# Host-side repacking of the projection weights into contiguous tiles, and a finer-grained start for the first load and the first two channel products

A Trainium2 kernel in raw Bass, reviewed for correctness before it was run.

## The reference

~~~python
import math
import jax, jax.numpy as jnp
from jax import lax
import numpy as np
D_MODEL = 1024
BATCH = 1
SEQ = 512
DEPTH = 1
CHUNK = 64
EPS = 1e-6
SSD_WIDTH = D_MODEL // 2
SSD_HEAD_DIM = 64
SSD_HEADS = SSD_WIDTH // SSD_HEAD_DIM
SSD_GROUPS = 2
SSD_HEADS_PER_GROUP = SSD_HEADS // SSD_GROUPS
SSD_STATE = 128
CONV_WIDTH = 4
SSD_CONV_CH = SSD_WIDTH + 2 * SSD_GROUPS * SSD_STATE
DIFF_WIDTH = D_MODEL - SSD_WIDTH
DIFF_HEADS = 4
DIFF_VDIM = DIFF_WIDTH // DIFF_HEADS
DIFF_QKDIM = DIFF_VDIM // 2
ROPE_DIM = DIFF_QKDIM // 4
ROPE_THETA = 500000.0
Q_BLOCK = 128
QK_COLS = DIFF_HEADS * 2 * DIFF_QKDIM
SPLITS = (SSD_WIDTH,
          SSD_WIDTH + SSD_CONV_CH,
          SSD_WIDTH + SSD_CONV_CH + SSD_HEADS,
          SSD_WIDTH + SSD_CONV_CH + SSD_HEADS + QK_COLS,
          SSD_WIDTH + SSD_CONV_CH + SSD_HEADS + 2 * QK_COLS)
IN_COLS = SPLITS[-1] + DIFF_WIDTH
MIX_WIDTH = SSD_WIDTH + DIFF_WIDTH
PEER_HEADS = 8
N_KEYS = 128
N_EXPERTS = N_KEYS * N_KEYS
PEER_KEY_DIM = 256
PEER_HALF = PEER_KEY_DIM // 2
PEER_TOPK = 16
PEER_TOKEN_BLOCK = 128
kernel_name = "hybrid_ssd_diffattn_peer_block"
def rmsnorm(x, w):
    xf = x.astype(jnp.float32)
    y = xf * lax.rsqrt(jnp.mean(xf * xf, axis=-1, keepdims=True) + EPS)
    return (y * w.astype(jnp.float32)).astype(x.dtype)
def rotary_tables(seq):
    inv = jnp.power(ROPE_THETA, -jnp.arange(0, ROPE_DIM, 2, dtype=jnp.float32) / ROPE_DIM)
    ang = jnp.arange(seq, dtype=jnp.float32)[:, None] * inv[None, :]
    return jnp.cos(ang), jnp.sin(ang)
def partial_rotary(x, cos, sin):
    half = ROPE_DIM // 2
    c = cos[:, None, None, :]
    s = sin[:, None, None, :]
    xf = x.astype(jnp.float32)
    x1, x2, xp = xf[..., :half], xf[..., half:ROPE_DIM], xf[..., ROPE_DIM:]
    out = jnp.concatenate([x1 * c - x2 * s, x1 * s + x2 * c, xp], axis=-1)
    return out.astype(x.dtype)
def causal_depthwise_conv(u, w, b):
    out = lax.conv_general_dilated(
        u, w[:, None, :].astype(u.dtype), window_strides=(1,),
        padding=[(CONV_WIDTH - 1, 0)],
        dimension_numbers=('NWC', 'WIO', 'NWC'),
        feature_group_count=u.shape[-1])
    return out + b.astype(u.dtype)
def ssd_branch(z, xbc, dt_raw, conv_w, conv_b, dt_bias, a_log, d_skip, norm_w):
    f32 = jnp.float32
    b, s, _ = z.shape
    nc = s // CHUNK
    G, HG = SSD_GROUPS, SSD_HEADS_PER_GROUP
    xbc = jax.nn.silu(causal_depthwise_conv(xbc, conv_w, conv_b))
    xs, bm, cm = jnp.split(xbc, [SSD_WIDTH, SSD_WIDTH + G * SSD_STATE], axis=-1)
    xs = xs.reshape(b, nc, CHUNK, G, HG, SSD_HEAD_DIM).astype(f32)
    bm = bm.reshape(b, nc, CHUNK, G, SSD_STATE).astype(f32)
    cm = cm.reshape(b, nc, CHUNK, G, SSD_STATE).astype(f32)
    dt = jax.nn.softplus(dt_raw.astype(f32) + dt_bias.astype(f32)).reshape(b, nc, CHUNK, G, HG)
    a = -jnp.exp(a_log.astype(f32)).reshape(G, HG)
    a_cs = jnp.cumsum(dt * a, axis=2)
    xdt = xs * dt[..., None]
    seg = a_cs[:, :, :, None] - a_cs[:, :, None, :]
    causal = jnp.tril(jnp.ones((CHUNK, CHUNK), dtype=bool))[:, :, None, None]
    decay = jnp.exp(jnp.where(causal, seg, -jnp.inf))
    cb = jnp.einsum('bclgn,bcsgn->bclsg', cm, bm)
    y_diag = jnp.einsum('bclsg,bclsgh,bcsghp->bclghp', cb, decay, xdt)
    decay_to_end = jnp.exp(a_cs[:, :, -1:] - a_cs)
    states = jnp.einsum('bclgn,bclgh,bclghp->bcghpn', bm, decay_to_end, xdt)
    chunk_decay = jnp.exp(a_cs[:, :, -1])
    def step(carry, inp):
        st, dc = inp
        return carry * dc[..., None, None] + st, carry
    init = jnp.zeros_like(states[:, 0])
    _, prev = lax.scan(step, init, (jnp.moveaxis(states, 1, 0), jnp.moveaxis(chunk_decay, 1, 0)))
    prev = jnp.moveaxis(prev, 0, 1)
    y_off = jnp.einsum('bclgn,bcghpn,bclgh->bclghp', cm, prev, jnp.exp(a_cs))
    y = y_diag + y_off + xs * d_skip.astype(f32).reshape(G, HG)[:, :, None]
    y = y.reshape(b, s, SSD_WIDTH)
    y = (y * jax.nn.silu(z.astype(f32))).reshape(b, s, G, SSD_WIDTH // G)
    y = y * lax.rsqrt(jnp.mean(y * y, axis=-1, keepdims=True) + EPS)
    y = y.reshape(b, s, SSD_WIDTH) * norm_w.astype(f32)
    return y.astype(z.dtype)
def diff_attention(q, k, v, qn_w, kn_w, lq1, lk1, lq2, lk2, subln_w, lambda_init, cos, sin):
    f32 = jnp.float32
    b, s, _ = q.shape
    nb = s // Q_BLOCK
    q = q.reshape(b, s, DIFF_HEADS, 2, DIFF_QKDIM)
    k = k.reshape(b, s, DIFF_HEADS, 2, DIFF_QKDIM)
    vf = v.reshape(b, s, DIFF_HEADS, DIFF_VDIM).astype(f32)
    q = partial_rotary(rmsnorm(q, qn_w), cos, sin).astype(f32)
    kf = partial_rotary(rmsnorm(k, kn_w), cos, sin).astype(f32)
    lam = (jnp.exp(jnp.sum(lq1.astype(f32) * lk1.astype(f32)))
           - jnp.exp(jnp.sum(lq2.astype(f32) * lk2.astype(f32))) + lambda_init)
    qb = jnp.moveaxis(q.reshape(b, nb, Q_BLOCK, DIFF_HEADS, 2, DIFF_QKDIM), 1, 0)
    k_chunk = jnp.arange(s) // CHUNK
    scale = DIFF_QKDIM ** -0.5
    def block(args):
        qi, i = args
        q_chunk = (i * Q_BLOCK + jnp.arange(Q_BLOCK)) // CHUNK
        mask = k_chunk[None, :] <= q_chunk[:, None]
        sc = jnp.einsum('bqhjd,bkhjd->bhjqk', qi, kf) * scale
        p = jax.nn.softmax(jnp.where(mask, sc, -jnp.inf), axis=-1)
        attn = p[:, :, 0] - lam * p[:, :, 1]
        return jnp.einsum('bhqk,bkhd->bqhd', attn, vf)
    o = lax.map(block, (qb, jnp.arange(nb)))
    o = jnp.moveaxis(o, 0, 1).reshape(b, s, DIFF_HEADS, DIFF_VDIM)
    o = rmsnorm(o, subln_w) * (1.0 - lambda_init)
    return o.reshape(b, s, DIFF_WIDTH).astype(v.dtype)
def peer_ffn(x, w_q, sub_keys, u, v):
    f32 = jnp.float32
    b, s, d = x.shape
    tb = PEER_TOKEN_BLOCK
    xt = x.reshape((b * s) // tb, tb, d)
    K = PEER_TOPK
    def block(xb):
        q = (xb @ w_q).reshape(tb, PEER_HEADS, 2, PEER_HALF).astype(f32)
        sc = jnp.einsum('thjd,hjnd->thjn', q, sub_keys.astype(f32))
        s_half, i_half = lax.top_k(sc, K)
        cand = (s_half[:, :, 0, :, None] + s_half[:, :, 1, None, :]).reshape(tb, PEER_HEADS, K * K)
        cand_idx = (i_half[:, :, 0, :, None] * N_KEYS + i_half[:, :, 1, None, :]).reshape(tb, PEER_HEADS, K * K)
        top_s, top_pos = lax.top_k(cand, K)
        idx = jnp.take_along_axis(cand_idx, top_pos, axis=-1)
        g = jax.nn.softmax(top_s, axis=-1)
        u_sel = u[idx]
        v_sel = v[idx]
        h = jax.nn.gelu(jnp.einsum('td,thkd->thk', xb, u_sel).astype(f32), approximate=False)
        return jnp.einsum('thk,thkd->td', (g * h).astype(xb.dtype), v_sel)
    out = lax.map(block, xt)
    return out.reshape(b, s, d).astype(x.dtype)
def setup_inputs(seed: int = 0) -> dict:
    key = jax.random.key(seed)
    ks = jax.random.split(key, 24)
    f32 = jnp.float32
    nrm = lambda k, shape, sc: jax.random.normal(k, shape, f32) * sc
    L = DEPTH
    dt0 = jnp.exp(jax.random.uniform(ks[5], (L, SSD_HEADS), f32) * (math.log(0.1) - math.log(0.001)) + math.log(0.001))
    return {
        'x': nrm(ks[0], (BATCH, SEQ, D_MODEL), 1.0),
        'mix_norm_w': 1.0 + nrm(ks[1], (L, D_MODEL), 0.05),
        'w_in': nrm(ks[2], (L, D_MODEL, IN_COLS), D_MODEL ** -0.5),
        'conv_w': nrm(ks[3], (L, CONV_WIDTH, SSD_CONV_CH), CONV_WIDTH ** -0.5),
        'conv_b': nrm(ks[4], (L, SSD_CONV_CH), 0.02),
        'dt_bias': dt0 + jnp.log(-jnp.expm1(-dt0)),
        'a_log': jnp.log(jax.random.uniform(ks[6], (L, SSD_HEADS), f32, 1.0, 16.0)),
        'd_skip': 1.0 + nrm(ks[7], (L, SSD_HEADS), 0.1),
        'ssd_norm_w': 1.0 + nrm(ks[8], (L, SSD_WIDTH), 0.05),
        'q_norm_w': 1.0 + nrm(ks[9], (L, DIFF_QKDIM), 0.05),
        'k_norm_w': 1.0 + nrm(ks[10], (L, DIFF_QKDIM), 0.05),
        'lambda_q1': nrm(ks[11], (L, DIFF_QKDIM), 0.1),
        'lambda_k1': nrm(ks[12], (L, DIFF_QKDIM), 0.1),
        'lambda_q2': nrm(ks[13], (L, DIFF_QKDIM), 0.1),
        'lambda_k2': nrm(ks[14], (L, DIFF_QKDIM), 0.1),
        'subln_w': 1.0 + nrm(ks[15], (L, DIFF_VDIM), 0.05),
        'w_out': nrm(ks[16], (L, MIX_WIDTH, D_MODEL), MIX_WIDTH ** -0.5),
        'ffn_norm_w': 1.0 + nrm(ks[17], (L, D_MODEL), 0.05),
        'peer_w_q': nrm(ks[18], (L, D_MODEL, PEER_HEADS * PEER_KEY_DIM), D_MODEL ** -0.5),
        'peer_sub_keys': nrm(ks[19], (L, PEER_HEADS, 2, N_KEYS, PEER_HALF), PEER_HALF ** -0.5),
        'peer_u': nrm(ks[20], (L, N_EXPERTS, D_MODEL), D_MODEL ** -0.5),
        'peer_v': nrm(ks[21], (L, N_EXPERTS, D_MODEL), 0.5),
    }
def reference(x, mix_norm_w, w_in, conv_w, conv_b, dt_bias, a_log, d_skip, ssd_norm_w,
              q_norm_w, k_norm_w, lambda_q1, lambda_k1, lambda_q2, lambda_k2, subln_w,
              w_out, ffn_norm_w, peer_w_q, peer_sub_keys, peer_u, peer_v):
    cos, sin = rotary_tables(x.shape[1])
    for layer in range(DEPTH):
        lambda_init = 0.8 - 0.6 * math.exp(-0.3 * layer)
        hn = rmsnorm(x, mix_norm_w[layer])
        proj = hn @ w_in[layer]
        z, xbc, dt_raw, q, k, v = jnp.split(proj, SPLITS, axis=-1)
        y_ssd = ssd_branch(z, xbc, dt_raw, conv_w[layer], conv_b[layer], dt_bias[layer],
                           a_log[layer], d_skip[layer], ssd_norm_w[layer])
        y_diff = diff_attention(q, k, v, q_norm_w[layer], k_norm_w[layer], lambda_q1[layer],
                                lambda_k1[layer], lambda_q2[layer], lambda_k2[layer],
                                subln_w[layer], lambda_init, cos, sin)
        x = x + jnp.concatenate([y_ssd, y_diff], axis=-1) @ w_out[layer]
        x = x + peer_ffn(rmsnorm(x, ffn_norm_w[layer]), peer_w_q[layer], peer_sub_keys[layer],
                         peer_u[layer], peer_v[layer])
    return x
_drawn_inputs = setup_inputs
def setup_inputs(seed=0):
    import zlib
    import numpy as np
    out = dict(_drawn_inputs(seed))
    spreads = {}
    factors = {}
    for name, (base, spread) in spreads.items():
        noise = np.random.default_rng([zlib.crc32(name.encode()), seed]).standard_normal(out[name].shape)
        drawn = base * np.exp(spread * noise) if base else spread * noise
        out[name] = __import__('jax').numpy.asarray(drawn.astype(out[name].dtype))
    for name, factor in factors.items():
        out[name] = (out[name] * factor).astype(out[name].dtype)
    return out
~~~

## The kernel before

This version passed the check below.

Parts that the change does not touch are left out, as marked.

~~~python
import math
import numpy as np
import concourse.bass as bass
from concourse import mybir
from contextlib import ExitStack
F32 = mybir.dt.float32
I32 = mybir.dt.int32
U32 = mybir.dt.uint32
ALU = mybir.AluOpType
ACT = mybir.ActivationFunctionType
AXX = mybir.AxisListType.X
P = 128
SEQ, DM = 512, 1024
NB = SEQ // P
KC = DM // P
HALF = 512
SSDW, HD, NH, NG, NST = 512, 64, 8, 2, 128
HPG = NH // NG
CONVW, CONVC = 4, 1024
CB = CONVC // P
DH, QKD, VD = 4, 64, 128
RD = 8
EPS = 1e-6
LAMBDA_INIT = 0.8 - 0.6 * math.exp(-0.3 * 0)
PH, TOPK, NKEY, NEXP = 8, 16, 128, 128 * 128
NSLOT = PH * TOPK
NEG = -3.0e38
NHALFW = 4
RING = 5
LAG = 44
MORE = 8
HB = NB // 2
HT = HB * P
UNIT = 2 * TOPK
NUNIT = HB * NSLOT // UNIT
NTOK = 4
NGRP = HT // NTOK
FIRSTJ = 64
LATE = 5
ACT_FROM = 0, 1
COL_Z, COL_XBC, COL_DT, COL_Q, COL_K, COL_V = 0, 512, 1536, 1544, 2056, 2568
R_DTB, R_ALOG, R_D, R_QN, R_KN, R_L = 0, 8, 16, 24, 88, 152
NROW = R_L + 4 * 64
C_ID, C_IOTA, C_TRI, C_COS, C_SIN = 0, 128, 256, 384, 384 + NB * RD
NCONST = C_SIN + NB * RD
V_MIX, V_SSD, V_SUB, V_CW, V_CB = 0, 8, 12, 13, 13 + CB * CONVW
V_FIRST = V_CB + CB
V_FFN = V_FIRST + TOPK
NCOLP = V_FFN + KC
COVER = (0, 2, 16), (2, 4, 8), (4, 8, 4), (8, 16, 2)
NCAND = sum((end - first) * n for first, end, n in COVER)
FIRST_OF = [sum((min(a, end) - first) * n for first, end, n in COVER if first < a) for a in range(TOPK)]
# ... lines 53 to 75 left out
def work_order():
# ... lines 77 to 79 left out
    place = [0]
    def rows(m):
        out = []
        while place[0] < len(stream) and (m or stream[place[0]][0] not in ("ru", "rv")):
# ... lines 84 to 166 left out
    for k, j in enumerate(range(FIRSTJ, NKEY)):
        if 0 < g < NGRP - 1:
            o += on("oh", g + 1)
        o += rows(1)
        if k >= 3:
            o += [("gm", n) for n in range(max(0, g - 3), g) if ("gm", n) not in o]
# ... lines 173 to 176 left out
        o += on("gw", j - 1)
        o += rows(1 + (k % 4 == 0))
    o += on("gm", NGRP - 1) + on("gw", NKEY - 1)
    left = 2 * LATE * UNIT - place_of_row()
    first, second, keys = pick(LATE)
    o += rows(left // 2) + [first] + rows(left // 4) + [second] + rows(left // 8) + [keys]
    for n in range(LATE + 1, NUNIT):
        first, second, keys = pick(n)
        o += rows(16) + [first] + rows(16) + [second] + rows(16) + [keys] + rows(16)
    o += rows(NSLOT * 2 * HB) + on("fin", 0)
    return o
def block_program(nc, x, x_t, w_in, w_out, w_q, keys_t, u, u_t, v, rows, ffn_w, cols, consts, out, away, x_kept):
    ctx = ExitStack()
    with ctx:
        def sb(name, shape, dt=F32):
            return ctx.enter_context(nc.sbuf_tensor(name, shape, dt))
        def sem(name):
            return ctx.enter_context(nc.semaphore(name))
        X = sb("X", [P, NB, DM])
        Y = sb("Y", [P, NB, DM])
        T8 = sb("T8", [P, 2, KC, HT])
        BIG = sb("BIG", [P, NKEY * HT])
        place = [0]
# ... lines 200 to 205 left out
        W = part(NHALFW * 4 * HALF).rearrange("p (a n) -> p a n", a=NHALFW)
        XBC = part(CB * (HT + CONVW - 1), "XBC").rearrange("p (c n) -> p c n", c=CB)
        ROWS = part(NROW)
        ONES = part(P)
        TRIC = part(NCONST - 2 * P)
        Q2F = part(2 * PH * HT)
        Q2 = Q2F.rearrange("p (a n) -> p a n", n=HT)
        XC = Q2F[:, 0:CB * HT].rearrange("p (c n) -> p c n", c=CB)
        Z = Q2F[:, CB * HT:CB * HT + 2 * HALF].rearrange("p (b n) -> p b n", b=2)
        Q = Q2F[:, CB * HT + 2 * HALF:].rearrange("p (b n) -> p b n", b=2)
        K = part(2 * HALF, "K").rearrange("p (b n) -> p b n", b=2)
        QT = part(DH * HT, "QT").rearrange("p (h n) -> p h n", h=DH)
        DABF = part(DM)
        DAB = DABF.rearrange("p (h n) -> p h n", n=P)
        FW = DABF
        SEGF = part(DM, "SEG")
        SEG = SEGF.rearrange("p (g n) -> p g n", g=NG)
        AT = SEGF[:, 0:SEQ]
        DTT = SEGF[0:NH, 0:SEQ]
        PPF = part(4 * HALF, "PP")
        PP = PPF.rearrange("p (a j n) -> p a j n", a=2, j=2)
        XS, XDT, XDTE = PPF[:, 0:SSDW], PPF[:, SSDW:2 * SSDW], PPF[:, 2 * SSDW:3 * SSDW]
        BM = PPF[:, 3 * SSDW:3 * SSDW + NG * NST]
        CBM = PPF[:, 3 * SSDW + NG * NST:].rearrange("p (g n) -> p g n", g=NG)
        ST = part(SSDW, "ST")
        TMP = part(2 * HALF).rearrange("p (a n) -> p a n", a=2)
        FREEJ = -(-place[0] // HT)
        place[0] = FREEJ * HT
        SCA0 = part(4 * HALF).rearrange("p (a n) -> p a n", a=4)
        V = part(NB * HALF, "V").rearrange("p (b n) -> p b n", b=NB)
        KT = part(DH * SEQ).rearrange("p (h n) -> p h n", h=DH)
        SCA1 = part(4 * HALF).rearrange("p (a n) -> p a n", a=4)
        SC = [SCA0, SCA1, V, KT]
        SCR = BIG[:, place[0]:]
        SCRJ = place[0] // HT
        HBUF = BIG[:, :].rearrange("p (j t) -> p j t", t=HT)
        ISELS = SCR[:, 1152:1664].rearrange("p (b j k) -> p b j k", b=HB, j=2)
        CONST = sb("CONST", [P, 2 * P])
        COLS = sb("COLS", [P, NCOLP])
        IDENT = CONST[:, C_ID:C_ID + P]
        IOTA = CONST[:, C_IOTA:C_IOTA + NKEY]
        TRI = TRIC[:, 0:P]
        COS, SIN = TRIC[:, P:P + NB * RD], TRIC[:, P + NB * RD:P + 2 * NB * RD]
        SS = sb("SS", [P, 8 * NB])
        DT = sb("DT", [P, NB, NH])
        DTS = sb("DTS", [P, 6, NB * NH])
        DA = sb("DA", [P, NB, NH])
        ACS = sb("ACS", [P, NB, 2 * NH])
        EACS = sb("EACS", [P, NB, NH])
        DTE = sb("DTE", [P, NB, NH])
        CD = sb("CD", [P, NB, NH])
        AH = sb("AH", [P, NH])
        UV = sb("UV", [P, RING, DM])
        SMALL = sb("SMALL", [P, 64])
        TOPV = SMALL[:, 32:64].rearrange("p (j k) -> p j k", j=2)
        MX = sb("MX", [P, 2, 2])
        NMX = sb("NMX", [P, 2, 2])
        SUMS = sb("SUMS", [P, DH * NB, 2])
        RS = sb("RS", [P, 3, DH])
        NSQ = sb("NSQ", [P, NB, NG + DH])
        LAM = sb("LAM", [P, 6])
        LT = TMP[:, 0, 0:QKD]
        DIAG = TMP[:, 0, 0:2 * P].rearrange("p (b n) -> p b n", n=P)
        XW = Y[:, 0:2, :].rearrange("p b (c n) -> p (b c) n", n=HT)
        NORM0 = TMP[:, 1, 0:HT]
        SQT = Q2F[:, 0:KC * HT].rearrange("p (c n) -> p c n", n=HT)
        WC = sb("WC", [P, 8])
        G = sb("G", [P, NB, NSLOT])
        IDX = sb("IDX", [P, HB, NSLOT], I32)
        H = sb("H", [P, 2, UNIT])
        HG = sb("HG", [P, 2, UNIT])
        KT3 = sb("KT3", [P, 4, HT])
        SQ = KT3[:, :, :].rearrange("p (b a) n -> p b (a n)", b=2)
        SC_BACK = T8[:, 1].rearrange("p c n -> p (c n)").rearrange("p (a n) -> p a n", a=4)
# ... lines 280 to 295 left out
        KEYS_A = Q2F[:, 0:PH * NKEY].rearrange("p (a n) -> p a n", n=NKEY)
        KEYS = Y[:, HB:NB, :].rearrange("p b (a n) -> p (b a) n", n=NKEY)
        ONEHOT = X[:, HB:NB, :].rearrange("p q (a i k) -> p q a i k", a=2, i=NTOK)
        STREAM = [T8[:, 0, 0:4, :].rearrange("p c n -> p (c n)"), T8[:, 0, 4:8, :].rearrange("p c n -> p (c n)"),
                  Y[:, HB, :], Y[:, HB + 1, :]]
        NS = len(STREAM)
        def u_place(j):
            return X[:, j, :] if j in (2, 3) else STREAM[j % NS]
        BANKS = ctx.enter_context(nc.psum_tensor("BANKS", [P, 8, HALF], F32))
        PS = [BANKS[:, i, :] for i in range(8)]
        ld_x = [sem(f"ld_x{i}") for i in range(NB)]
        xw_done, sq_v, f_act = sem("xw_done"), sem("sq_v"), sem("f_act")
        ld_t, ld_cols, diag_ready, scale_full = [sem("ld_t0"), sem("ld_t1")], sem("ld_cols"), sem("diag_ready"), sem("scale_full")
        ld_id, ld_par, ld_fw, ld_keys, ones_set = (sem(n) for n in ("ld_id", "ld_par", "ld_fw", "ld_keys", "ones_set"))
        w_full = [sem(f"w_full{i}") for i in range(NHALFW)]
        sq_done, rs_half, rs_done, y_ready, t_full, t_done = (sem(n) for n in (
            "sq_done", "rs_half", "rs_done", "y_ready", "t_full", "t_done"))
        proj_full, proj_free, fill_full, fill_done, conv_done, xc_done, halo_done = (sem(n) for n in (
            "proj_full", "proj_free", "fill_full", "fill_done", "conv_done", "xc_done", "halo_done"))
        dt_step, dt_act, da_ready = sem("dt_step"), sem("dt_act"), sem("da_ready")
        dab_ready, ssd_in, ssd_in_free, seg_full, seg_ready, seg_exp = (sem(n) for n in (
            "dab_ready", "ssd_in", "ssd_in_free", "seg_full", "seg_ready", "seg_exp"))
        m_ready, xdt_ready, y_full, yoff_full, st_full, y_free, st_ready, y_sq = (sem(n) for n in (
            "m_ready", "xdt_ready", "y_full", "yoff_full", "st_full", "y_free", "st_ready", "y_sq"))
        qk_ready, qk_sq = sem("qk_ready"), sem("qk_sq")
        ut_full, ut_done = sem("ut_full"), sem("ut_done")
        sc_full, mx_ready, exp_done, at_ready, att_full, att_done, pv_full, o_sq = (sem(n) for n in (
            "sc_full", "mx_ready", "exp_done", "at_ready", "att_full", "att_done", "pv_full", "o_sq"))
        yrs_half, yrs_done = sem("yrs_half"), sem("yrs_done")
        res_full, res_free = sem("res_full"), sem("res_free")
        q2_full, q2_done, ks_full, ks_done = (sem(n) for n in ("q2_full", "q2_done", "ks_full", "ks_done"))
        chosen, g_raw, g_exp, idx_ready = (sem(n) for n in ("chosen", "g_raw", "g_exp", "idx_ready"))
        ld_upper = sem("ld_upper")
        t_late, dense_keys, n_half, f_half = sem("t_late"), sem("dense_keys"), sem("n_half"), sem("f_half")
        used, h_ready, gelu_done = sem("used"), sem("h_ready"), sem("gelu_done")
        row_in = [sem(f"row_in{i}") for i in range(RING + MORE)]
# ... lines 332 to 339 left out
        ORDER = work_order()
        nth = lambda names: {s: i for i, s in enumerate(s for s in ORDER if s[0] in names)}
        JOB = {s: n for s, n in nth(("x", "dt", "acs", "z", "q", "k", "v", "qt")).items()}
        fills = [s for s in JOB if s[0] == "x" and s[1] >= CB]
        JOB = {s: n for n, s in enumerate(s for s in JOB if s not in fills)}
        NORMS, TURNS, ROOTS = nth(("N", "F")), nth(("T",)), nth(("q1", "k1", "N"))
        SQUARES, RES = nth(("qs", "ks")), nth(("R0", "R1"))
        ROWSEQ = nth(("ru", "rv"))
# ... lines 348 to 355 left out
        WEIGHED = {j: n for n, j in enumerate(j for j in range(NKEY) if KW[j])}
        COPIED = {g: n for n, g in enumerate(g for g in range(NGRP) if JS[g] < NKEY)}
        kind_of = lambda n: 2 if n >= NUNIT else int(n >= LATE)
        CHOSEN = nth(("r",))
        EXPS = nth(("e",))
        DENSE = {t: m for m, t in enumerate(t for t in ORDER if t[0] == "y" and t[1] >= NUNIT)}
        RAW = {n: m for m, n in enumerate(n for step, n in ORDER if step == "y" and ("e", n) in EXPS)}
        POS = {s: i for i, s in enumerate(ORDER)}
        rows_until = lambda step: sum(s[0] in ("ru", "rv") for s in ORDER[:POS[step]])
        FIRST_V = rows_until(("gm", NGRP - 1))
# ... lines 366 to 380 left out
        SPACES = spaces()
        LAST_IN = {}
# ... lines 383 to 403 left out
        PLACES = ring_places()
        CLOSED = {}
# ... lines 406 to 419 left out
        def turned(b):
            return (t_done, 2 * KC + TURNS[("T", b)] + 1), (t_late, TURNS[("T", b)] + 1)
        def t_count(b):
            return 2 * TURNS[("T", b)]
        v_bank = lambda b: 1 if b == NB - 1 else 2
        w_bank = lambda i: 0 if PH <= i < 2 * PH else i % 2
        def T_BANK(kind, b):
            return {(1, 1): 4, (1, 3): 4, (2, 2): 6, (2, 3): 4}.get((kind, b), 0)
        drained = lambda name, b: JOB[(name, b)] + 1
        in_x = [(w_in, COL_XBC), (w_in, COL_XBC + HALF)]
        zqkv = [(w_in, COL_Z), (w_in, COL_Q), (w_in, COL_K), (w_in, COL_V)]
        wo = [(w_out, 0), (w_out, HALF)]
        wq = [(w_q, i * HALF) for i in range(4)]
        tiles = in_x + zqkv + in_x + wo + [zqkv[2]] + wq[0:2] + [zqkv[0], zqkv[1], zqkv[3]] + wq[2:4] + wo + wq
        products_of = ([(proj_full, drained("x", 3)), (proj_full, drained("x", 7))]
                       + [(proj_full, drained(n, 1)) for n in "zqkv"]
                       + [(fill_full, 4), (fill_full, 8), (res_full, RES[("R0", 1)] + 1), (res_full, RES[("R1", 1)] + 1), (proj_full, drained("k", 3))]
                       + [(q2_full, 4), (q2_full, 8)] + [(proj_full, drained(n, 3)) for n in "zqv"]
                       + [(q2_full, 12), (q2_full, 16)]
                       + [(res_full, RES[("R0", 3)] + 1), (res_full, RES[("R1", 3)] + 1)]
                       + [(q2_full, 2 * PH + 4 * (i + 1)) for i in range(2)])
        WDT = K[:, 0, 0:KC * NH]
        block = ctx.enter_context(nc.Block())
        @block.sync
        def _(sp):
            def load(b):
                sp.dma_start(X[:, b, :], x[b * P:(b + 1) * P, :]).then_inc(ld_x[b], 16)
            def load_tile(n, mat, c0):
                for half in range(2):
                    s = (2 * n + half) % NHALFW
                    src = mat[half * 4 * P:(half + 1) * 4 * P, c0:c0 + HALF].rearrange("(c p) n -> p c n", p=P)
                    sp.dma_start(W[:, s, :].rearrange("p (c n) -> p c n", n=HALF), src).then_inc(w_full[s], 16)
            sp.dma_start(COLS[:], cols).then_inc(ld_cols, 16)
            sp.dma_start(T8[:, 0], x_t[:, 0]).then_inc(ld_t[0], 16)
            load_tile(0, *tiles[0])
            load(2)
            load(3)
            sp.dma_start(CONST[:], consts[:, 0:2 * P]).then_inc(ld_id, 16)
            sp.dma_start(T8[:, 1], x_t[:, 1]).then_inc(ld_t[1], 16)
            sp.dma_start(WDT.rearrange("p (c n) -> p c n", n=NH),
                         w_in[:, COL_DT:COL_DT + NH].rearrange("(c p) n -> p c n", p=P)).then_inc(ld_par, 16)
            sp.dma_start(TRIC, consts[:, 2 * P:NCONST]).then_inc(ld_par, 16)
            sp.dma_start(ROWS, rows).then_inc(ld_par, 16)
            for n, (mat, c0) in enumerate(tiles):
                if n == 0:
                    continue
                if n == 3:
                    load(0)
                    load(1)
                if n == 3:
                    sp.wait_ge(sq_done, 2)
                    sp.dma_start(KEYS, keys_t).then_inc(ld_keys, 16)
                if n == 18:
                    sp.wait_ge(yoff_full, NB - 1)
                    sp.dma_start(KEYS_A, keys_t[:, PH:2 * PH, :]).then_inc(ld_keys, 16)
                if n == 8:
                    sp.wait_ge(y_free, 6)
                    sp.dma_start(FW, ffn_w).then_inc(ld_fw, 16)
                if n in (22, 23):
                    sp.wait_ge(ut_full, 2 * NB - 2 * (n == 22))
                    part = slice((n - 22) * PH, (n - 21) * PH)
                    sp.dma_start(KEYS[:, part, :], keys_t[:, part, :]).then_inc(ld_keys if n == 22 else ld_upper, 16)
                if n >= 2:
                    sp.wait_ge(*products_of[n - 2])
                load_tile(n, mat, c0)
            sp.wait_ge(f_act, 2 * HB)
            sp.dma_start(x_kept, X[:, HB:NB, :].rearrange("p b n -> p (b n)")).then_inc(x_away, 16)
            for j in range(NKEY):
                if j in (2, 3):
                    sp.wait_ge(x_away, 16)
                if j == 24:
                    sp.wait_ge(ks_done, 8)
                    sp.dma_start(away, SCA1[:, 1:4, :].rearrange("p a n -> p (a n)")).then_inc(sc_away, 16)
                if j in (6, 7):
                    sp.wait_ge(ks_full, 12 if j == 6 else 16)
                if j >= NS:
                    sp.wait_ge(hd_full, j - NS + 1)
                sp.dma_start(u_place(j), u_t[j]).then_inc(u_in[j % NS], 16)
            v_j = v.rearrange("(i j) n -> j i n", j=NKEY)
            for j in range(NKEY):
                if j < NS:
                    sp.wait_ge(hd_full, NKEY - (NKEY - 1 - j) % NS)
                else:
                    if j == NS:
                        sp.wait_ge(hd_full, NKEY)
                        sp.wait_ge(sc_away, 16)
                        sp.dma_start(SC_BACK[:, 1:4, :].rearrange("p a n -> p (a n)"), away).then_inc(sc_back, 16)
                    if j == 2 * NS:
                        sp.wait_ge(gb_full, NGRP)
                        sp.wait_ge(x_away, 16)
                        sp.dma_start(X[:, HB:NB, :].rearrange("p b n -> p (b n)"), x_kept).then_inc(x_back, 16)
                    sp.wait_ge(vd_full, j - NS + 1)
                sp.dma_start(STREAM[j % NS], v_j[j]).then_inc(v_in[j % NS], 16)
# ... lines 513 to 520 left out
        def _(pe):
            tile = [0]
            read_by = [(y_free, 6), (y_free, 6)]
            def bank_01(c, signal, count):
                pe.wait_ge(*read_by[c])
                read_by[c] = (signal, count)
                return PS[c]
            def transpose_block(kind, b):
                for c in range(2):
# ... lines 530 to 548 left out
                    last.then_inc(ut_full if kind == 2 else t_full, 1)
            def weights_in(halves=2):
                n = tile[0]
                tile[0] += 2
                for half in range(halves):
                    pe.wait_ge(w_full[(n + half) % NHALFW], 16 * ((n + half) // NHALFW + 1))
                return n
            job = [0]
            def next_bank():
                j = job[0]
                job[0] += 1
                if j >= 4:
                    pe.wait_ge(proj_free, j - 3)
                return PS[4 + j % 4]
            def scale_map(half):
                if half == 0:
                    pe.wait_ge(ones_set, 1)
                    pe.wait_ge(sq_v, 1)
                    for c in range(2):
                        last = nc.tensor.matmul(PS[0][:, 0:HT], ONES, SQT[:, c, :], start=(c == 0), stop=(c == 1))
                else:
                    for b in range(2):
                        pe.wait_ge(diag_ready, b + 1)
                        last = nc.tensor.matmul(PS[1][:, b * P:(b + 1) * P], ONES, DIAG[:, b, :], start=True, stop=True)
                last.then_inc(scale_full, 1)
            def channels(half, cb, n, bank, signal, halves=(), raw=False):
                src = XW if raw else T8[:, half]
                for c in range(KC):
                    if raw and (cb, c) == (0, 4):
                        pe.wait_ge(w_full[(n + 1) % NHALFW], 16)
                    if len(halves) == KC or halves and c % 4 == 0:
                        pe.wait_ge(*halves[c * len(halves) // KC])
                    wt = W[:, (n + c // 4) % NHALFW, (c % 4) * HALF + cb % 4 * P:(c % 4) * HALF + (cb % 4 + 1) * P]
                    last = nc.tensor.matmul(bank[:, 0:HT], wt, src[:, c, :], start=(c == 0), stop=(c == KC - 1))
                last.then_inc(signal, 1)
            def tokens(b, n, bank, signal, halves=()):
                for c in range(KC):
                    if halves and c % 4 == 0:
                        pe.wait_ge(*halves[c // 4])
                    wt = W[:, (n + c // 4) % NHALFW, (c % 4) * HALF:(c % 4 + 1) * HALF]
                    last = nc.tensor.matmul(bank[:, :], T8[:, b // 2, c, b % 2 * P:(b % 2 + 1) * P], wt,
                                            start=(c == 0), stop=(c == KC - 1))
                last.then_inc(signal, 1)
            def ssd_maps(b):
                tok = slice(b % 2 * P, (b % 2 + 1) * P)
# ... lines 594 to 653 left out
            def transpose_map(i):
# ... lines 655 to 657 left out
                for kb in range(i // DH + 1):
                    last = nc.tensor.transpose(PS[3][:, kb * P:(kb + 1) * P],
                                               PP[:, i % 2, 0, kb * P:(kb + 1) * P], IDENT)
                last.then_inc(att_full, 1)
            def values(i):
                b, h = i // DH, i % DH
                pe.wait_ge(att_done, i + 1)
                if i % 8 == 0:
                    pe.wait_ge(y_free, 6 * (i // 8 + 1))
                elif h == 0 and v_bank(b) == 2:
                    pe.wait_ge(y_ready, y_count(1, b - 1))
                elif h == 0:
                    bank_01(1, y_ready, y_count(1, b))
                for kb in range(b + 1):
                    last = nc.tensor.matmul(PS[v_bank(b)][:, h * P:(h + 1) * P], AT[:, kb * P:(kb + 1) * P],
                                            V[:, kb, h * P:(h + 1) * P], start=(kb == 0), stop=(kb == b))
                last.then_inc(pv_full, 1)
            wo_at = [0, 0]
            for step, i in ORDER:
                if step == "x":
                    half, cb = i // CB, i % CB
                    if cb % 4 == 0:
                        n = weights_in(2 if i else 1)
                    if half == 0:
                        made = {0: xw_done, 2: t_done}
                        channels(0, cb, n, next_bank(), proj_full,
                                 [(made[cb], c + 1) for c in range(KC)] if cb in made else (), cb < 2)
                        if cb == 0:
                            scale_map(0)
                    else:
                        channels(1, cb, n, bank_01(cb % 2, fill_done, cb + 1), fill_full)
                elif step == "dt" and i == 0:
                    pe.wait_ge(ld_par, 48)
                    bank = next_bank()
                    for half in range(2):
                        if half:
                            scale_map(1)
                        for c in range(KC):
                            if half:
                                pe.wait_ge(t_done, KC + c + 1)
                            last = nc.tensor.matmul(bank[0:NH, half * HT:(half + 1) * HT], WDT[:, c * NH:(c + 1) * NH],
                                                    T8[:, half, c, :], start=(c == 0), stop=(c == KC - 1))
                    last.then_inc(proj_full, 1)
                elif step == "dt":
                    pe.wait_ge(proj_free, drained("dt", 0))
                    bank = next_bank()
                    for b in range(NB):
                        last = nc.tensor.transpose(bank[:, b * NH:(b + 1) * NH], DTT[:, b * P:(b + 1) * P],
                                                   IDENT[0:NH, 0:NH])
                    last.then_inc(proj_full, 1)
                elif step == "acs":
                    pe.wait_ge(da_ready, 1)
                    bank = next_bank()
                    for b in range(NB):
                        nc.tensor.matmul(bank[:, b * 16:b * 16 + NH], TRI, DA[:, b, :], start=True, stop=True)
                        last = nc.tensor.matmul(bank[:, b * 16 + NH:b * 16 + 16], ONES, DA[:, b, :],
                                                start=True, stop=True)
                    last.then_inc(proj_full, 1)
                elif step in ("z", "q", "k", "v"):
                    if i % 2 == 0:
# ... lines 718 to 725 left out
                elif step == "qt":
# ... lines 727 to 729 left out
                    for h in range(DH):
                        last = nc.tensor.transpose(bank[:, h * P:(h + 1) * P], src[:, b, h * P:(h + 1) * P], IDENT)
                    last.then_inc(proj_full, 1)
                elif step == "A":
                    scores(i)
# ... lines 735 to 826 left out
        def _(act):
            act.wait_ge(ones_set, 1)
            nc.scalar.activation(RS[:, 0, 0:1], ONES[:, 0:1], ACT.Sqrt)
            act.wait_ge(ld_t[0], 16)
            act.wait_ge(ld_cols, 16)
            for c in range(KC):
                nc.scalar.activation(XW[:, c, :], T8[:, 0, c, :], ACT.Copy, scale=COLS[:, V_MIX + c:V_MIX + c + 1])\
                    .then_inc(xw_done, 1)
            act.wait_ge(rs_half, 1)
            nc.scalar.activation(NORM0, NORM0, ACT.Sqrt).then_inc(rs_done, 1)
            for b in (2, 3):
                act.wait_ge(ld_x[b], 16)
                nc.scalar.activation(Y[:, b, :], X[:, b, :], ACT.Square, accum_out=SS[:, b:b + 1]).then_inc(sq_done, 1)
# ... lines 840 to 842 left out
            def drain_bank(dst, func=ACT.Copy, view=None, scale=1.0):
                j = job[0]
                job[0] += 1
                act.wait_ge(proj_full, j + 1)
                src = PS[4 + j % 4][:, :] if view is None else view(PS[4 + j % 4])
                nc.scalar.activation(dst, src, func, scale=scale).then_inc(proj_free, 1)
            for step, i in ORDER:
                if step == "x":
# ... lines 851 to 866 left out
                elif step == "dt":
# ... lines 868 to 871 left out
                    nc.scalar.activation(DTS[:, 3], DTS[:, 2], ACT.Ln).then_inc(dt_act, 1)
                    nc.scalar.activation(AH[:, :], ROWS[:, R_ALOG:R_ALOG + NH], ACT.Exp).then_inc(dt_act, 1)
                    act.wait_ge(lam_step, 2)
                    nc.scalar.activation(LAM[:, 2:4], LAM[:, 0:2], ACT.Exp).then_inc(lam_act, 1)
                elif step == "acs":
                    drain_bank(ACS[:, :, :].rearrange("p b h -> p (b h)"), view=lambda t: t[:, 0:NB * 2 * NH])
                elif step == "ea":
                    act.wait_ge(proj_free, drained("acs", 0))
                    nc.scalar.activation(EACS[:, :, :], ACS[:, :, 0:NH], ACT.Exp).then_inc(dt_act, 1)
                    nc.scalar.activation(CD[:, :, :], ACS[:, :, NH:2 * NH], ACT.Exp).then_inc(dt_act, 1)
                    act.wait_ge(dt_step, 3)
                    nc.scalar.activation(DTE[:, :, :], DTE[:, :, :], ACT.Exp).then_inc(dt_act, 1)
# ... lines 884 to 916 left out
                elif step in ("qs", "ks"):
# ... lines 918 to 922 left out
                    for b in range(2):
                        nc.scalar.activation(SQ[:, b, :], src[:, b, :], ACT.Square).then_inc(qk_sq, 1)
                elif step == "qt":
                    half, dst, b = i // 4, (QT, KT)[(i // 2 + i // 4) % 2], i % 2
# ... lines 927 to 1058 left out
        def _(dve):
# ... lines 1060 to 1064 left out
            tt, ts, stt = nc.vector.tensor_tensor, nc.vector.tensor_scalar, nc.vector.scalar_tensor_tensor
            def inverse_mean(dst, src, n):
                link(ts(dst, src, 1.0 / n, EPS, ALU.mult, ALU.add))
                return nc.vector.reciprocal(dst, dst)
            def evacuate_transposes(b):
                dve.wait_ge(t_full, t_count(b) + 1)
                src = PS[2 if b == 2 else T_BANK(1, b)][:, :].rearrange("p (i n) -> p i n", n=P)
                tt(T8[:, b // 2, 0:4, b % 2 * P:(b % 2 + 1) * P], src, bc(WC[:, 0:4], 2, P), ALU.mult).then_inc(t_done, 1)
            nc.vector.memset(ONES, 1.0).then_inc(ones_set, 1)
            link(nc.vector.memset(XBC[:, :, 0:CONVW - 1], 0.0))
            dve.wait_ge(ld_t[0], 16)
            for c in (0, 4):
                part = T8[:, 0, c:c + 4, :]
                last = tt(SQT[:, c:c + 4, :], part, part, ALU.mult)
            link(last)
            link(tt(SQT[:, 0:4, :], SQT[:, 0:4, :], SQT[:, 4:8, :], ALU.add))
            tt(SQT[:, 0:2, :], SQT[:, 0:2, :], SQT[:, 2:4, :], ALU.add).then_inc(sq_v, 1)
            for half in range(2):
                if half == 0:
# ... lines 1084 to 1092 left out
                if half:
                    for b in range(2):
                        ts(DIAG[:, b, :], IDENT, SS[:, 2 + b:3 + b], None, ALU.mult).then_inc(diag_ready, 1)
                    dve.wait_ge(ld_t[1], 16)
                    dve.wait_ge(scale_full, 2)
                for c in range(KC):
                    if half == 0:
                        if c in (0, 7):
                            cb = c // 7
                            dve.wait_ge(proj_full, cb + 1)
                            tt(XBC[:, cb, CONVW - 1:], PS[4 + cb][:, 0:HT], NORM0, ALU.mult).then_inc(proj_free, 1)
                        dve.wait_ge(xw_done, c + 1)
                    stt(T8[:, half, c, :], T8[:, half, c, :], COLS[:, V_MIX + c:V_MIX + c + 1],
                        PS[1][:, 0:HT] if half else NORM0, ALU.mult, ALU.mult).then_inc(t_done, 1)
            dve.wait_ge(ld_par, 48)
            nc.vector.tensor_copy(WC[:, 0:4], COLS[:, V_SSD:V_SSD + 4])
            link(ts(WC[:, 4:8], COLS[:, V_SUB:V_SUB + 1].broadcast_to([P, 4]), 1.0 - LAMBDA_INIT, None, ALU.mult))
# ... lines 1110 to 1135 left out
            def convolve(i):
                half, cb = i // CB, i % CB
                if half == 0:
                    dve.wait_ge(proj_free, drained("x", cb))
                else:
                    dve.wait_ge(fill_done, cb + 1)
                    dve.wait_ge(st_full, 2)
                w = lambda k: COLS[:, V_CW + cb * CONVW + k:V_CW + cb * CONVW + k + 1]
# ... lines 1144 to 1149 left out
            def head_squares(name, half):
# ... lines 1151 to 1155 left out
                inverse_mean(SS[:, 0:16], SS[:, 0:16], QKD).then_inc(yrs_half, 1)
            def norm_and_rotate(src, col, root, first, half):
                nw = ROWS[:, col:col + QKD]
                dve.wait_ge(yrs_done, root + 1)
# ... lines 1160 to 1205 left out
            def ssd_third(b):
# ... lines 1207 to 1216 left out
                tt(y, y, Z[:, b % 2, :], ALU.mult).then_inc(y_free, 1)
            def top16(rows):
                for vals, values, places in rows:
                    last = nc.vector.max(values[:, 0:8], vals)
# ... lines 1221 to 1232 left out
            def choose(b, h):
                n = b * (PH // 2) + h // 2
                _, CAND, _, TOPS, _, _, POS, TOPI, _, _ = pick_space(kind_of(n))
# ... lines 1236 to 1249 left out
            def keys_of_choice(n):
                b, q = n // 4, n % 4
                OH, _, ISELU, TOPS, TOPIF, PABF, POS, TOPI, PAB, STEP = pick_space(kind_of(n))
# ... lines 1253 to 1304 left out
            for step, i in ORDER:
# ... lines 1306 to 1312 left out
                elif step == "ea":
                    dve.wait_ge(proj_free, drained("acs", 0))
                    tt(DTE[:, :, :], ACS[:, :, NH:2 * NH], ACS[:, :, 0:NH], ALU.subtract).then_inc(dt_step, 1)
                elif step == "S1":
                    ssd_first(i)
# ... lines 1318 to 1369 left out
                elif step == "F":
# ... lines 1371 to 1376 left out
                    for c, signal in enumerate((f_half, y_ready)):
                        part = slice(c * HALF, (c + 1) * HALF)
                        stt(Y[:, i, part], X[:, i, part], SS[:, i:i + 1], FW[:, part], ALU.mult, ALU.mult)\
                            .then_inc(signal, 1)
                elif step == "r":
                    choose(i // PH, i % PH)
# ... lines 1383 to 1431 left out
        def _(pool):
            ROWS_IN_ORDER = list(ROWSEQ)
# ... lines 1434 to 1447 left out
def kernel(**inputs):
    import concourse.bacc as bacc
    from concourse.bass_utils import run_bass_kernel_spmd as run
    f = {k: np.asarray(a) for k, a in inputs.items()}
    vec = lambda name: f[name].reshape(-1)
    rows = np.concatenate([vec(n) for n in ("dt_bias", "a_log", "d_skip", "q_norm_w", "k_norm_w",
                                            "lambda_q1", "lambda_k1", "lambda_q2", "lambda_k2")])
    cols = np.concatenate([
        vec("mix_norm_w").reshape(8, P).T, vec("ssd_norm_w").reshape(4, P).T, vec("subln_w").reshape(1, P).T,
        f["conv_w"][0].T.reshape(CB, P, CONVW).transpose(1, 0, 2).reshape(P, CB * CONVW),
        vec("conv_b").reshape(CB, P).T, np.broadcast_to(np.array(FIRST_OF, np.float32), (P, TOPK)),
        vec("ffn_norm_w").reshape(KC, P).T], axis=1)
    inv = np.power(np.float32(500000.0), -np.arange(0, 16, 2, dtype=np.float32) / np.float32(16))
    ang = np.arange(SEQ, dtype=np.float32)[:, None] * inv[None, :].astype(np.float32)
    table = lambda t: t.astype(np.float32).reshape(NB, P, RD).transpose(1, 0, 2).reshape(P, NB * RD)
    consts = np.concatenate([np.eye(P, dtype=np.float32),
                             np.broadcast_to(np.arange(NKEY, dtype=np.float32), (P, NKEY)),
                             np.triu(np.ones((P, P), np.float32)), table(np.cos(ang)), table(np.sin(ang))], axis=1)
    arrays = {
        "x": f["x"][0], "x_t": f["x"][0].reshape(2, HT, KC, P).transpose(3, 0, 2, 1), "w_in": f["w_in"][0], "w_out": f["w_out"][0], "w_q": f["peer_w_q"][0],
        "keys_t": f["peer_sub_keys"][0].reshape(2 * PH, NKEY, P).transpose(2, 0, 1),
        "u": f["peer_u"][0],
        "u_t": f["peer_u"][0].reshape(NKEY, NKEY, KC, P).transpose(1, 3, 2, 0).reshape(NKEY, P, DM),
        "v": f["peer_v"][0], "rows": np.broadcast_to(rows, (P, NROW)),
        "ffn_w": np.broadcast_to(vec("ffn_norm_w"), (P, DM)), "cols": cols, "consts": consts,
    }
    arrays = {k: np.ascontiguousarray(a) for k, a in arrays.items()}
    nc = bacc.Bacc("TRN2", target_bir_lowering=False, num_devices=1)
    args = [nc.dram_tensor(k, a.shape, F32, kind="ExternalInput").ap() for k, a in arrays.items()]
    args.append(nc.dram_tensor("out", (SEQ, DM), F32, kind="ExternalOutput").ap())
    args += [nc.dram_tensor(k, (P, n * HALF), F32, kind="Internal").ap() for k, n in (("away", 3), ("x_kept", 4))]
    block_program(nc, *args)
    r = run(nc, [arrays], core_ids=[0])
    return r.results[0]["out"].reshape(1, SEQ, DM)
~~~

## The change

The projection matrices are repacked on the host so that each half tile arrives as one contiguous row per partition, and the small dt columns become their own input `w_dt`. The first transfers of `x_t` and of the first weight tile are cut into pieces with their own semaphores, so that scaling, squaring and matmuls can begin on the first piece. A new `first_channels` runs the first two channel blocks together: both take contraction chunks 0 to 3, then the sum-of-squares product runs, then both take chunks 4 to 7. The tensor engine therefore has work while the second halves are still arriving.

~~~diff
--- before.py
+++ after.py
@@ -38,8 +38,9 @@
 FIRSTJ = 64
 LATE = 5
 ACT_FROM = 0, 1
 COL_Z, COL_XBC, COL_DT, COL_Q, COL_K, COL_V = 0, 512, 1536, 1544, 2056, 2568
+IN_TILES = (COL_XBC, COL_XBC + 512, COL_Z, COL_Q, COL_K, COL_V)
 R_DTB, R_ALOG, R_D, R_QN, R_KN, R_L = 0, 8, 16, 24, 88, 152
 NROW = R_L + 4 * 64
 C_ID, C_IOTA, C_TRI, C_COS, C_SIN = 0, 128, 256, 384, 384 + NB * RD
 NCONST = C_SIN + NB * RD
@@ -184,9 +185,9 @@
         first, second, keys = pick(n)
         o += rows(16) + [first] + rows(16) + [second] + rows(16) + [keys] + rows(16)
     o += rows(NSLOT * 2 * HB) + on("fin", 0)
     return o
-def block_program(nc, x, x_t, w_in, w_out, w_q, keys_t, u, u_t, v, rows, ffn_w, cols, consts, out, away, x_kept):
+def block_program(nc, x, x_t, w_in, w_dt, w_out, w_q, keys_t, u, u_t, v, rows, ffn_w, cols, consts, out, away, x_kept):
     ctx = ExitStack()
     with ctx:
         def sb(name, shape, dt=F32):
             return ctx.enter_context(nc.sbuf_tensor(name, shape, dt))
@@ -305,8 +306,9 @@
         PS = [BANKS[:, i, :] for i in range(8)]
         ld_x = [sem(f"ld_x{i}") for i in range(NB)]
         xw_done, sq_v, f_act = sem("xw_done"), sem("sq_v"), sem("f_act")
         ld_t, ld_cols, diag_ready, scale_full = [sem("ld_t0"), sem("ld_t1")], sem("ld_cols"), sem("diag_ready"), sem("scale_full")
+        ld_t_upper, w_first = sem("ld_t_upper"), sem("w_first")
         ld_id, ld_par, ld_fw, ld_keys, ones_set = (sem(n) for n in ("ld_id", "ld_par", "ld_fw", "ld_keys", "ones_set"))
         w_full = [sem(f"w_full{i}") for i in range(NHALFW)]
         sq_done, rs_half, rs_done, y_ready, t_full, t_done = (sem(n) for n in (
             "sq_done", "rs_half", "rs_done", "y_ready", "t_full", "t_done"))
@@ -425,12 +427,11 @@
         w_bank = lambda i: 0 if PH <= i < 2 * PH else i % 2
         def T_BANK(kind, b):
             return {(1, 1): 4, (1, 3): 4, (2, 2): 6, (2, 3): 4}.get((kind, b), 0)
         drained = lambda name, b: JOB[(name, b)] + 1
-        in_x = [(w_in, COL_XBC), (w_in, COL_XBC + HALF)]
-        zqkv = [(w_in, COL_Z), (w_in, COL_Q), (w_in, COL_K), (w_in, COL_V)]
-        wo = [(w_out, 0), (w_out, HALF)]
-        wq = [(w_q, i * HALF) for i in range(4)]
+        in_x, zqkv = [w_in[0], w_in[1]], [w_in[i] for i in range(2, 6)]
+        wo = [w_out[0], w_out[1]]
+        wq = [w_q[i] for i in range(4)]
         tiles = in_x + zqkv + in_x + wo + [zqkv[2]] + wq[0:2] + [zqkv[0], zqkv[1], zqkv[3]] + wq[2:4] + wo + wq
         products_of = ([(proj_full, drained("x", 3)), (proj_full, drained("x", 7))]
                        + [(proj_full, drained(n, 1)) for n in "zqkv"]
                        + [(fill_full, 4), (fill_full, 8), (res_full, RES[("R0", 1)] + 1), (res_full, RES[("R1", 1)] + 1), (proj_full, drained("k", 3))]
@@ -443,25 +444,26 @@
         @block.sync
         def _(sp):
             def load(b):
                 sp.dma_start(X[:, b, :], x[b * P:(b + 1) * P, :]).then_inc(ld_x[b], 16)
-            def load_tile(n, mat, c0):
+            def load_tile(n, mat):
                 for half in range(2):
                     s = (2 * n + half) % NHALFW
-                    src = mat[half * 4 * P:(half + 1) * 4 * P, c0:c0 + HALF].rearrange("(c p) n -> p c n", p=P)
-                    sp.dma_start(W[:, s, :].rearrange("p (c n) -> p c n", n=HALF), src).then_inc(w_full[s], 16)
+                    sp.dma_start(W[:, s, :], mat[half]).then_inc(w_full[s], 16)
             sp.dma_start(COLS[:], cols).then_inc(ld_cols, 16)
-            sp.dma_start(T8[:, 0], x_t[:, 0]).then_inc(ld_t[0], 16)
-            load_tile(0, *tiles[0])
+            sp.dma_start(T8[:, 0, 0:4], x_t[:, 0, 0:4]).then_inc(ld_t[0], 16)
+            sp.dma_start(W[:, 0, 0:2 * HALF], tiles[0][0][:, 0:2 * HALF]).then_inc(w_first, 16)
+            sp.dma_start(T8[:, 0, 4:8], x_t[:, 0, 4:8]).then_inc(ld_t_upper, 16)
+            sp.dma_start(W[:, 0, 2 * HALF:], tiles[0][0][:, 2 * HALF:]).then_inc(w_full[0], 16)
+            sp.dma_start(W[:, 1, :], tiles[0][1]).then_inc(w_full[1], 16)
             load(2)
             load(3)
             sp.dma_start(CONST[:], consts[:, 0:2 * P]).then_inc(ld_id, 16)
             sp.dma_start(T8[:, 1], x_t[:, 1]).then_inc(ld_t[1], 16)
-            sp.dma_start(WDT.rearrange("p (c n) -> p c n", n=NH),
-                         w_in[:, COL_DT:COL_DT + NH].rearrange("(c p) n -> p c n", p=P)).then_inc(ld_par, 16)
+            sp.dma_start(WDT, w_dt).then_inc(ld_par, 16)
             sp.dma_start(TRIC, consts[:, 2 * P:NCONST]).then_inc(ld_par, 16)
             sp.dma_start(ROWS, rows).then_inc(ld_par, 16)
-            for n, (mat, c0) in enumerate(tiles):
+            for n, mat in enumerate(tiles):
                 if n == 0:
                     continue
                 if n == 3:
                     load(0)
@@ -480,9 +482,9 @@
                     part = slice((n - 22) * PH, (n - 21) * PH)
                     sp.dma_start(KEYS[:, part, :], keys_t[:, part, :]).then_inc(ld_keys if n == 22 else ld_upper, 16)
                 if n >= 2:
                     sp.wait_ge(*products_of[n - 2])
-                load_tile(n, mat, c0)
+                load_tile(n, mat)
             sp.wait_ge(f_act, 2 * HB)
             sp.dma_start(x_kept, X[:, HB:NB, :].rearrange("p b n -> p (b n)")).then_inc(x_away, 16)
             for j in range(NKEY):
                 if j in (2, 3):
@@ -570,13 +572,30 @@
                     for b in range(2):
                         pe.wait_ge(diag_ready, b + 1)
                         last = nc.tensor.matmul(PS[1][:, b * P:(b + 1) * P], ONES, DIAG[:, b, :], start=True, stop=True)
                 last.then_inc(scale_full, 1)
-            def channels(half, cb, n, bank, signal, halves=(), raw=False):
-                src = XW if raw else T8[:, half]
+            def first_channels():
+                n = weights_in(0)
+                banks = [next_bank(), next_bank()]
+                pe.wait_ge(w_first, 16)
+                for c0 in (0, 4):
+                    if c0:
+                        scale_map(0)
+                        pe.wait_ge(w_full[1], 16)
+                    for cb, bank in enumerate(banks):
+                        for c in range(c0, c0 + 4):
+                            if cb == 0:
+                                pe.wait_ge(xw_done, c + 1)
+                            if (cb, c) == (0, 2):
+                                pe.wait_ge(w_full[0], 16)
+                            wt = W[:, n + c // 4, (c % 4) * HALF + cb * P:(c % 4) * HALF + (cb + 1) * P]
+                            last = nc.tensor.matmul(bank[:, 0:HT], wt, XW[:, c, :], start=(c == 0), stop=(c == KC - 1))
+                        if c0:
+                            last.then_inc(proj_full, 1)
+                return n
+            def channels(half, cb, n, bank, signal, halves=()):
+                src = T8[:, half]
                 for c in range(KC):
-                    if raw and (cb, c) == (0, 4):
-                        pe.wait_ge(w_full[(n + 1) % NHALFW], 16)
                     if len(halves) == KC or halves and c % 4 == 0:
                         pe.wait_ge(*halves[c * len(halves) // KC])
                     wt = W[:, (n + c // 4) % NHALFW, (c % 4) * HALF + cb % 4 * P:(c % 4) * HALF + (cb % 4 + 1) * P]
                     last = nc.tensor.matmul(bank[:, 0:HT], wt, src[:, c, :], start=(c == 0), stop=(c == KC - 1))
@@ -675,17 +694,16 @@
             wo_at = [0, 0]
             for step, i in ORDER:
                 if step == "x":
                     half, cb = i // CB, i % CB
-                    if cb % 4 == 0:
-                        n = weights_in(2 if i else 1)
-                    if half == 0:
-                        made = {0: xw_done, 2: t_done}
+                    if i == 0:
+                        n = first_channels()
+                    elif cb % 4 == 0:
+                        n = weights_in()
+                    if half == 0 and cb >= 2:
                         channels(0, cb, n, next_bank(), proj_full,
-                                 [(made[cb], c + 1) for c in range(KC)] if cb in made else (), cb < 2)
-                        if cb == 0:
-                            scale_map(0)
-                    else:
+                                 [(t_done, c + 1) for c in range(KC)] if cb == 2 else ())
+                    elif half:
                         channels(1, cb, n, bank_01(cb % 2, fill_done, cb + 1), fill_full)
                 elif step == "dt" and i == 0:
                     pe.wait_ge(ld_par, 48)
                     bank = next_bank()
@@ -829,8 +847,10 @@
             nc.scalar.activation(RS[:, 0, 0:1], ONES[:, 0:1], ACT.Sqrt)
             act.wait_ge(ld_t[0], 16)
             act.wait_ge(ld_cols, 16)
             for c in range(KC):
+                if c == 4:
+                    act.wait_ge(ld_t_upper, 16)
                 nc.scalar.activation(XW[:, c, :], T8[:, 0, c, :], ACT.Copy, scale=COLS[:, V_MIX + c:V_MIX + c + 1])\
                     .then_inc(xw_done, 1)
             act.wait_ge(rs_half, 1)
             nc.scalar.activation(NORM0, NORM0, ACT.Sqrt).then_inc(rs_done, 1)
@@ -1073,8 +1093,10 @@
             nc.vector.memset(ONES, 1.0).then_inc(ones_set, 1)
             link(nc.vector.memset(XBC[:, :, 0:CONVW - 1], 0.0))
             dve.wait_ge(ld_t[0], 16)
             for c in (0, 4):
+                if c:
+                    dve.wait_ge(ld_t_upper, 16)
                 part = T8[:, 0, c:c + 4, :]
                 last = tt(SQT[:, c:c + 4, :], part, part, ALU.mult)
             link(last)
             link(tt(SQT[:, 0:4, :], SQT[:, 0:4, :], SQT[:, 4:8, :], ALU.add))
@@ -1462,10 +1484,15 @@
     table = lambda t: t.astype(np.float32).reshape(NB, P, RD).transpose(1, 0, 2).reshape(P, NB * RD)
     consts = np.concatenate([np.eye(P, dtype=np.float32),
                              np.broadcast_to(np.arange(NKEY, dtype=np.float32), (P, NKEY)),
                              np.triu(np.ones((P, P), np.float32)), table(np.cos(ang)), table(np.sin(ang))], axis=1)
+    by_tile = lambda a, starts: np.stack([a[:, c:c + HALF].reshape(2, 4, P, HALF).transpose(0, 2, 1, 3).reshape(2, P, 4 * HALF)
+                                          for c in starts])
     arrays = {
-        "x": f["x"][0], "x_t": f["x"][0].reshape(2, HT, KC, P).transpose(3, 0, 2, 1), "w_in": f["w_in"][0], "w_out": f["w_out"][0], "w_q": f["peer_w_q"][0],
+        "x": f["x"][0], "x_t": f["x"][0].reshape(2, HT, KC, P).transpose(3, 0, 2, 1),
+        "w_in": by_tile(f["w_in"][0], IN_TILES),
+        "w_dt": f["w_in"][0][:, COL_DT:COL_DT + NH].reshape(KC, P, NH).transpose(1, 0, 2).reshape(P, KC * NH),
+        "w_out": by_tile(f["w_out"][0], (0, HALF)), "w_q": by_tile(f["peer_w_q"][0], range(0, 4 * HALF, HALF)),
         "keys_t": f["peer_sub_keys"][0].reshape(2 * PH, NKEY, P).transpose(2, 0, 1),
         "u": f["peer_u"][0],
         "u_t": f["peer_u"][0].reshape(NKEY, NKEY, KC, P).transpose(1, 3, 2, 0).reshape(NKEY, P, DM),
         "v": f["peer_v"][0], "rows": np.broadcast_to(rows, (P, NROW)),
~~~

## The check

The check is the build for the chip, then a run in the instruction-level simulator with its race detector on. The run must end, and the outputs must be finite and agree with the reference within bounds. The ways it can end:

A. it passes
B. a data race: two accesses to the same memory (SBUF, PSUM or DRAM) that nothing orders, a PSUM bank conflict among them
C. a semaphore race: a wait that different increments can meet, or an increment or clear that is not ordered with a wait and can change what the wait sees
D. deadlock or hang: instructions wait on each other for ever, whether the build finds the cycle, the simulator stops, or the run times out
E. NaN or inf turns up in an output or on the way
F. wrong values: finite, but they differ from the reference by more than the check allows
G. a read of memory that was never written or still holds another tile's data, or an access out of bounds
H. the build refuses the kernel: no space, an operand or instruction that the hardware rules do not allow, or a check of the builder such as low-precision accumulation
I. the chip stops the program with an error

## The review, before the run

**Weight slot 0 and its semaphores.** Slot 0 is now filled by two DMAs. `W[:, 0, 0:2 * HALF]` raises `w_first`, and `W[:, 0, 2 * HALF:]` raises `w_full[0]`.
- Chunk c reads columns `(c % 4) * HALF + cb * P`. Chunks 0 and 1 lie in columns 0 to 1023, and chunks 2 and 3 in 1024 to 2047.
- PE waits `w_first` before chunk 0, `w_full[0]` at `(cb, c) == (0, 2)`, and `w_full[1]` before the upper pass. Block 1 follows block 0 in each pass, so it inherits these waits.
- `w_full[0]` still gains exactly 16 for tile 0. The later formula `16 * ((n + half) // NHALFW + 1)` therefore holds: half tile 4 waits for 32.
- `weights_in(0)` advances the tile counter by 2 and returns 0, so blocks 2 and 3 read slots 0 and 1, already waited for.
- The refill of slot 0 by tile 2 waits `(proj_full, drained("x", 3))`. PE reaches that only after consuming `w_first` and `w_full[0]`, so the rewrite is ordered and no second increment can meet the first wait.

**PSUM.** Two accumulation groups are open at once, in `PS[4]` and `PS[5]`, with `scale_map(0)` writing `PS[0]` between the passes.
- The Trainium skill's page "PSUM — Partial Sum Buffer" says a first matmul clears written bits only in its own 2 KiB bank. Each `PS[i]` is 512 fp32, one bank, so no group disturbs another.
- Each bank still sees c = 0 to 7 in order, with `start=(c == 0)`.
- `proj_full` rises after block 0's chunk 7, then after block 1's. This matches DVE's `dve.wait_ge(proj_full, cb + 1)` on `PS[4 + cb]`.

**Job numbering.** `first_channels` takes jobs 0 and 1, the numbers DVE already assumes. At step `("x", 1)` no branch fires on PE. Job 4 still waits `proj_free` 1. Block 2 still needs all eight `t_done`, so DVE's two `proj_free` increments precede ACT's first.

**Deadlock.** The upper pass needs `sq_v`, `xw_done` 5 to 8 and `w_full[1]`.
- `sq_v` depends only on `ld_t[0]`, `ld_t_upper` and DVE's own work.
- ACT finishes all eight XW chunks before it waits `rs_half`.
- DVE waits for `proj_full` only after the scale is done, and `scale_map(0)` does not need `proj_full`. There is no cycle.
- SP has no wait before the first pieces.

**T8 half 0.** ACT waits `ld_t_upper` at c = 4, and DVE waits it before squaring chunks 4 to 7. DVE overwrites `T8[:, 0, c]` after both loads and after `xw_done` c + 1. PE reads T8 only behind `t_done`.

**XW.** PE waits `xw_done` c + 1 at block 0 for every c, and block 1 uses the same four chunks afterwards. Both products end before `proj_full` 2, as before.

**Layouts.**
- `by_tile` maps row `half*512 + cc*128 + p` to `[half, p, cc*512 + col]`, the layout that the old `(c p) n -> p c n` load produced.
- `IN_TILES` is XBC, XBC + 512, Z, Q, K, V, which matches `w_in[0]`, `w_in[1]` and `zqkv`.
- `w_dt[p, c*8 + h]` matches `WDT[:, c * NH:(c + 1) * NH]`, and `ld_par` still receives 3 × 16 = 48.
- The order of `arrays` matches the new signature: `w_dt` follows `w_in` in both.
- DMA shapes agree: [128, 2048] for half tiles, [128, 1024] for each piece of slot 0, [128, 4, 256] for T8 and [128, 64] for `WDT`.

**Numerics and resources.** Operands and summation order per output are unchanged. Two semaphores are added. The visible ones number about 100 against 256 in hardware, though some declarations are not shown.

**Least trusted place.** `first_channels` deserves the least trust, for its interleaved groups and the split of slot 0. Each of its reads has a wait that covers it. The remaining doubt is omitted code that might rely on `ld_t[0]` for the whole of T8 half 0. The visible readers of the raw load are all covered by the new waits.

Chances: A 94%, B 1.5%, C 1%, D 1%, E 0.3%, F 0.7%, G 0.5%, H 0.8%, I 0.2%.

Forecast: A.

## The result

The version passed the check. It also gave the right result on a Trainium2 chip.

## Why

The version passed, and it gave the right result on the chip. No run with a part left out is shown, so each "would have" below is not run.

**Slot 0 in two pieces.** The pieces carry separate semaphores. `W[:, 0, 0:2 * HALF]` raises `w_first`, and `W[:, 0, 2 * HALF:]` raises `w_full[0]`. Chunk c reads from column `(c % 4) * HALF`, so chunks 0 and 1 lie in columns 0 to 1023 and chunks 2 and 3 in 1024 to 2047. PE waits `pe.wait_ge(w_first, 16)` before any product and `pe.wait_ge(w_full[0], 16)` at `(cb, c) == (0, 2)`. In each pass block 1's products follow block 0's in program order on the same engine, so it needs no waits of its own.

Had both pieces raised `w_full[0]`, a wait for 16 could have been met by a mixture of their increments. The count would also have been 32 after tile 0, which is what half tile 4 waits for by `16 * ((n + half) // NHALFW + 1)`. The extra semaphore keeps `w_full[0]` at 16 per half tile.

**Refill.** Tile 2 maps to slots 0 and 1, since (2·2) % 4 = 0. SP first waits `products_of[0]`, which is `(proj_full, drained("x", 3))`. PE raises that count only after all products of blocks 0 to 3 from the first tile.

**Tile counter.** `weights_in(0)` runs no wait but still executes `tile[0] += 2`. Leaving the call out would have made the next `weights_in()` return 0 again, and block 4's group would have been misaligned with its weights.

**Interleaved accumulation.** The two open groups sit in `PS[4]` and `PS[5]`, and `scale_map(0)` writes `PS[0]` between the passes. These are three different banks, and each of `PS[4]` and `PS[5]` sees c = 0 to 7 with one `start=(c == 0)`. Had both groups shared a bank, the second start would have cleared the written bits of the first. Its next product, chunk 4, would then have overwritten the partial sum. The Trainium skill's page "PSUM — Partial Sum Buffer" gives this rule.

**Signals to the Vector engine.** In `first_channels`, `proj_full` rises only under `if c0:`, once after each block's chunk 7. DVE waits `dve.wait_ge(proj_full, cb + 1)` and reads `PS[4 + cb]`, so block 0's bank pairs with count 1 and block 1's with count 2. An increment in the first pass as well would have let DVE read half a sum.

**The split activation load.** The first two readers of the raw `T8[:, 0, 4:8]` in the printed code gained a wait: ACT at `if c == 4`, DVE's squares at `if c:`. The third, the in-place scaling by DVE, comes behind DVE's own `ld_t_upper` wait and behind `link(last)` after its squares, and waits `xw_done` for ACT's read.

**No cycle.** On PE, `scale_map(0)` stands before the upper pass and waits `ones_set` and `sq_v`. DVE raises both before its first `proj_full` wait. The upper pass also needs `xw_done` 5 to 8, and ACT produces all eight before it waits `rs_half`.

**Layout.** `by_tile` puts row `half*512 + c*128 + p` at `[half, p, c*512 + col]`, which is what the old `"(c p) n -> p c n"` load put in the slot. Without the transpose on the host the shapes would still have fitted, and the values would have been wrong. `w_dt` keeps the same order for eight columns, and its place in `arrays` matches the signature.

**Not settled.** The left-out lines include part of DVE's scaling step and many later uses of the banks. That these hold rests on the pass and the chip run alone. No timing is shown, so whether the split saves time is open.

## On a chip

A simulator pass leaves open the real order in which the parts of several transfers land, since the Trainium skill's page "DMA: Bandwidth & Descriptors" says that one transfer is finished only at its full 16 and that transfers are not ordered among themselves. Here each piece of the split loads has its own semaphore and a wait for 16, by the code. The version was also run on a Trainium2 chip with the right result, though how many runs that was is not shown.

## The review in hindsight

The forecast was right. The deciding step was the account of slot 0: `w_full[0]` "still gains exactly 16 for tile 0", set against the columns each chunk reads and the place of the `(0, 2)` wait. That closed both the early read and the drift of later counts.

The second deciding step was to name the banks of the two open groups, `PS[4]` and `PS[5]`, apart from `PS[0]` of the scale map. With that, the interleaving keeps each sum whole.

The review also checked that a step with no branch on PE, `("x", 1)`, leaves the job count at two, and that the host layout equals the old load pattern. Its statement that DVE "waits for `proj_full` only after the scale is done" leans partly on lines that are left out. The printed order of `sq_v` before any such wait is enough for the absence of a cycle there. No real flaw was found.

## What to carry to other kernels

When one load is cut into pieces that are waited for one by one, give each piece its own semaphore and check that the old semaphore keeps its total, because later waits are computed from it. Then list every reader of the whole buffer and see which piece's wait it has. When two accumulations are interleaved, write down the bank of each and confirm that each has one start and that its reader's wait can be met only after its last product. When a layout moves to the host, map one general index through the old access pattern and the new reshape.
